# Projection tile order and the interleaving plan for the mixer phase

A Trainium2 kernel in raw Bass, reviewed for correctness before it was run.

## The reference

~~~python
import math
import jax, jax.numpy as jnp
from jax import lax
import numpy as np
D_MODEL = 1024
BATCH = 1
SEQ = 1024
DEPTH = 1
CTX_LEN = 256
GRID_W = 64
D_MIX = D_MODEL
D_LRU = D_MIX // 2
LRU_BLOCKS = 8
LRU_BLOCK_W = D_LRU // LRU_BLOCKS
CONV_W = 4
LRU_C = 8.0
GLA_HEADS = 4
D_GLA_V = D_MIX - D_LRU
D_GLA_K = D_GLA_V // 2
GLA_DK = D_GLA_K // GLA_HEADS
GLA_DV = D_GLA_V // GLA_HEADS
GATE_RANK = 16
GATE_TAU = 16.0
GLA_CHUNK = 64
N_EXPERTS = 32
TOP_K = 4
D_EXPERT = D_MODEL
SWIGLU_LIMIT = 7.0
SWIGLU_ALPHA = 1.702
MOE_BLOCK = 128
N_MOD = 6
DEEPNORM_ALPHA = (2.0 * DEPTH) ** 0.25
DEEPNORM_BETA = (8.0 * DEPTH) ** -0.25
LN_EPS = 1e-5
RMS_EPS = 1e-6
SPLIT_SIZES = (D_LRU, D_LRU, D_GLA_K, D_GLA_K, D_GLA_V, D_GLA_V, GATE_RANK)
D_IN = sum(SPLIT_SIZES)
SPLIT_POINTS = tuple(sum(SPLIT_SIZES[:i + 1]) for i in range(len(SPLIT_SIZES) - 1))
kernel_name = "hymba_rglru_gla_moe_dit_layer"
f32 = jnp.float32
def layer_norm(x, g, b):
    xf = x.astype(f32)
    mu = xf.mean(-1, keepdims=True)
    var = jnp.square(xf - mu).mean(-1, keepdims=True)
    return ((xf - mu) * lax.rsqrt(var + LN_EPS) * g.astype(f32) + b.astype(f32)).astype(x.dtype)
def ada_mod(cvec, w, b):
    m = jax.nn.silu(cvec) @ w + b
    return jnp.split(m[..., None, :], N_MOD, axis=-1)
def modulate(x, shift, scale):
    return x * (1.0 + scale) + shift
def centred_dwconv(u, w, b):
    pad_l = CONV_W // 2
    pad_r = CONV_W - 1 - pad_l
    L = u.shape[-2]
    up = jnp.pad(u, [(0, 0)] * (u.ndim - 2) + [(pad_l, pad_r), (0, 0)])
    out = b
    for tap in range(CONV_W):
        out = out + up[..., tap:tap + L, :] * w[tap]
    return out
def to_col_major(t, rows):
    B_, L, C = t.shape
    return t.reshape(B_, rows, GRID_W, C).transpose(0, 2, 1, 3).reshape(B_, L, C)
def from_col_major(t, rows):
    B_, L, C = t.shape
    return t.reshape(B_, GRID_W, rows, C).transpose(0, 2, 1, 3).reshape(B_, L, C)
def _linear_combine(left, right):
    a_l, b_l = left
    a_r, b_r = right
    return a_l * a_r, a_r * b_l + b_r
def rglru_scan(u, h0, w_a, b_a, w_x, b_x, lam):
    B_, L, _ = u.shape
    ub = u.reshape(B_, L, LRU_BLOCKS, LRU_BLOCK_W)
    r = jax.nn.sigmoid(jnp.einsum('blnc,ncd->blnd', ub, w_a).reshape(B_, L, D_LRU) + b_a)
    i = jax.nn.sigmoid(jnp.einsum('blnc,ncd->blnd', ub, w_x).reshape(B_, L, D_LRU) + b_x)
    log_a = (-LRU_C * jax.nn.softplus(-lam.astype(f32))) * r.astype(f32)
    a = jnp.exp(log_a)
    b = jnp.sqrt(-jnp.expm1(2.0 * log_a)) * (i * u).astype(f32)
    b = b.at[:, 0].add(a[:, 0] * h0)
    _, h = lax.associative_scan(_linear_combine, (a, b), axis=1)
    return h
def gla_chunked(q, k, v, log_alpha, s0):
    B_, H, L, _ = q.shape
    n = L // GLA_CHUNK
    def chunks(t):
        return t.astype(f32).reshape(B_, H, n, GLA_CHUNK, t.shape[-1])
    qc, kc, vc, lac = chunks(q), chunks(k), chunks(v), chunks(log_alpha)
    bcum = jnp.cumsum(lac, axis=-2)
    btot = bcum[..., -1:, :]
    q_dec = qc * jnp.exp(bcum)
    k_dec = kc * jnp.exp(-bcum)
    k_end = kc * jnp.exp(btot - bcum)
    mask = jnp.tril(jnp.ones((GLA_CHUNK, GLA_CHUNK), dtype=bool))
    scores = jnp.where(mask, jnp.einsum('bhnik,bhnjk->bhnij', q_dec, k_dec), 0.0)
    o_intra = jnp.einsum('bhnij,bhnjv->bhniv', scores, vc)
    chunk_kv = jnp.einsum('bhnjk,bhnjv->bhnkv', k_end, vc)
    decay_tot = jnp.exp(btot[..., 0, :])
    def step(s, inp):
        dec, kv = inp
        return dec[..., None] * s + kv, s
    s_final, s_starts = lax.scan(step, s0, (jnp.moveaxis(decay_tot, 2, 0), jnp.moveaxis(chunk_kv, 2, 0)))
    s_starts = jnp.moveaxis(s_starts, 0, 2)
    o_inter = jnp.einsum('bhnik,bhnkv->bhniv', q_dec, s_starts)
    o = (o_intra + o_inter).reshape(B_, H, L, GLA_DV)
    return o, s_final
def mix_stream(u, rows, lru_init, gla_init, w_in, conv_w, conv_b, lru_wa, lru_ba, lru_wx, lru_bx,
               lru_lam, gla_wa, gla_ba):
    B_, L, _ = u.shape
    proj = u @ w_in
    x_lru, gate_lru, q, k, v, g, a_low = jnp.split(proj, SPLIT_POINTS, axis=-1)
    if rows is None:
        x_lru = centred_dwconv(x_lru, conv_w, conv_b)
    else:
        x_lru = centred_dwconv(x_lru.reshape(B_, rows, GRID_W, D_LRU), conv_w, conv_b).reshape(B_, L, D_LRU)
        q, k, v, a_low = (to_col_major(t, rows) for t in (q, k, v, a_low))
    def heads(t):
        return t.reshape(B_, L, GLA_HEADS, -1).transpose(0, 2, 1, 3)
    qh = heads(q) * (GLA_DK ** -0.5)
    kh = heads(k)
    vh = heads(v)
    lru_states, gla_states, h_dirs, o_dirs = [], [], [], []
    for d in range(2):
        xs = x_lru if d == 0 else jnp.flip(x_lru, 1)
        h = rglru_scan(xs, lru_init[d], lru_wa[d], lru_ba[d], lru_wx[d], lru_bx[d], lru_lam[d])
        lru_states.append(h[:, -1])
        h_dirs.append(h if d == 0 else jnp.flip(h, 1))
        la = heads(jax.nn.log_sigmoid((a_low @ gla_wa[d] + gla_ba[d]).astype(f32)) / GATE_TAU)
        seqs = (qh, kh, vh, la) if d == 0 else tuple(jnp.flip(t, 2) for t in (qh, kh, vh, la))
        o, s = gla_chunked(*seqs, gla_init[d])
        gla_states.append(s)
        o_dirs.append(o if d == 0 else jnp.flip(o, 2))
    h_lru = h_dirs[0] + h_dirs[1]
    o_gla = (o_dirs[0] + o_dirs[1]).transpose(0, 2, 1, 3).reshape(B_, L, D_GLA_V)
    if rows is not None:
        o_gla = from_col_major(o_gla, rows)
    return (h_lru, gate_lru, o_gla, g), jnp.stack(lru_states), jnp.stack(gla_states)
def merge_heads(h_lru, gate_lru, o_gla, g, gla_norm_g, w_out):
    y_lru = h_lru * jax.nn.gelu(gate_lru.astype(f32))
    B_, L, _ = o_gla.shape
    oh = o_gla.reshape(B_, L, GLA_HEADS, GLA_DV)
    oh = oh * lax.rsqrt(jnp.mean(jnp.square(oh), -1, keepdims=True) + RMS_EPS)
    y_gla = oh.reshape(B_, L, D_GLA_V) * gla_norm_g.astype(f32) * jax.nn.silu(g.astype(f32))
    y = jnp.concatenate([y_lru, y_gla], axis=-1).astype(w_out.dtype)
    return y @ w_out
def moe_ffn(h, w_router, b_router, w_gate, b_gate, w_up, b_up, w_down, b_down):
    B_, L, D = h.shape
    xt = h.reshape(-1, D)
    T = xt.shape[0]
    logits = (xt @ w_router + b_router).astype(f32)
    top_v, top_i = lax.top_k(logits, TOP_K)
    top_w = jax.nn.softmax(top_v, axis=-1)
    n_assign = T * TOP_K
    expert_flat = top_i.reshape(-1)
    token_flat = jnp.arange(n_assign, dtype=jnp.int32) // TOP_K
    w_flat = top_w.reshape(-1)
    order = jnp.argsort(expert_flat)
    e_sorted = expert_flat[order]
    counts = jnp.bincount(expert_flat, length=N_EXPERTS)
    starts = jnp.cumsum(counts) - counts
    padded = (counts + MOE_BLOCK - 1) // MOE_BLOCK * MOE_BLOCK
    pad_ends = jnp.cumsum(padded)
    pad_starts = pad_ends - padded
    rank = jnp.arange(n_assign, dtype=jnp.int32) - starts[e_sorted]
    dest = pad_starts[e_sorted] + rank
    n_blocks = -(-(n_assign + N_EXPERTS * (MOE_BLOCK - 1)) // MOE_BLOCK)
    n_rows = n_blocks * MOE_BLOCK
    row_token = jnp.zeros((n_rows,), jnp.int32).at[dest].set(token_flat[order])
    row_weight = jnp.zeros((n_rows,), f32).at[dest].set(w_flat[order])
    block_expert = jnp.minimum(
        jnp.searchsorted(pad_ends, jnp.arange(n_blocks, dtype=jnp.int32) * MOE_BLOCK, side='right'),
        N_EXPERTS - 1)
    def expert_block(args):
        tok, e = args
        xb = xt[tok]
        gate = jnp.minimum(xb @ w_gate[e] + b_gate[e], SWIGLU_LIMIT)
        up = jnp.clip(xb @ w_up[e] + b_up[e], -SWIGLU_LIMIT, SWIGLU_LIMIT)
        act = (up + 1.0) * gate * jax.nn.sigmoid(SWIGLU_ALPHA * gate)
        return act @ w_down[e] + b_down[e]
    y_rows = lax.map(expert_block, (row_token.reshape(n_blocks, MOE_BLOCK), block_expert))
    y_rows = y_rows.reshape(n_rows, D) * row_weight[:, None].astype(y_rows.dtype)
    y = jnp.zeros_like(xt).at[row_token].add(y_rows.astype(xt.dtype))
    return y.reshape(B_, L, D)
def setup_inputs(seed: int = 0) -> dict:
    key = jax.random.key(seed)
    ks = jax.random.split(key, 32)
    nrm = lambda k, shape, s: jax.random.normal(k, shape, f32) * s
    a_init = jax.random.uniform(ks[13], (DEPTH, 2, D_LRU), f32, 0.9, 0.999)
    root = a_init ** (1.0 / LRU_C)
    lru_lam = jnp.log(root) - jnp.log1p(-root)
    return {
        "x": nrm(ks[0], (BATCH, SEQ, D_MODEL), 1.0),
        "c": nrm(ks[1], (BATCH, D_MODEL), 1.0),
        "ctx": nrm(ks[2], (BATCH, CTX_LEN, D_MODEL), 1.0),
        "c_ctx": nrm(ks[3], (D_MODEL,), 1.0),
        "w_ada": nrm(ks[4], (DEPTH, D_MODEL, N_MOD * D_MODEL), 0.5 * D_MODEL ** -0.5),
        "b_ada": nrm(ks[5], (DEPTH, N_MOD * D_MODEL), 0.02),
        "w_in": nrm(ks[6], (DEPTH, D_MODEL, D_IN), D_MODEL ** -0.5),
        "conv_w": nrm(ks[7], (DEPTH, CONV_W, D_LRU), CONV_W ** -0.5),
        "conv_b": nrm(ks[8], (DEPTH, D_LRU), 0.02),
        "lru_wa": nrm(ks[9], (DEPTH, 2, LRU_BLOCKS, LRU_BLOCK_W, LRU_BLOCK_W), LRU_BLOCK_W ** -0.5),
        "lru_ba": nrm(ks[10], (DEPTH, 2, D_LRU), 0.02),
        "lru_wx": nrm(ks[11], (DEPTH, 2, LRU_BLOCKS, LRU_BLOCK_W, LRU_BLOCK_W), LRU_BLOCK_W ** -0.5),
        "lru_bx": nrm(ks[12], (DEPTH, 2, D_LRU), 0.02),
        "lru_lam": lru_lam,
        "gla_wa": nrm(ks[14], (DEPTH, 2, GATE_RANK, D_GLA_K), GATE_RANK ** -0.5),
        "gla_ba": nrm(ks[15], (DEPTH, 2, D_GLA_K), 0.1),
        "gla_norm_g": 1.0 + nrm(ks[16], (DEPTH, D_GLA_V), 0.02),
        "w_out": nrm(ks[17], (DEPTH, D_MIX, D_MODEL), DEEPNORM_BETA * D_MIX ** -0.5),
        "ln1_g": 1.0 + nrm(ks[18], (DEPTH, D_MODEL), 0.02),
        "ln1_b": nrm(ks[19], (DEPTH, D_MODEL), 0.02),
        "w_router": nrm(ks[20], (DEPTH, D_MODEL, N_EXPERTS), D_MODEL ** -0.5),
        "b_router": nrm(ks[21], (DEPTH, N_EXPERTS), 0.01),
        "w_gate": nrm(ks[22], (DEPTH, N_EXPERTS, D_MODEL, D_EXPERT), D_MODEL ** -0.5),
        "b_gate": nrm(ks[23], (DEPTH, N_EXPERTS, D_EXPERT), 0.02),
        "w_up": nrm(ks[24], (DEPTH, N_EXPERTS, D_MODEL, D_EXPERT), D_MODEL ** -0.5),
        "b_up": nrm(ks[25], (DEPTH, N_EXPERTS, D_EXPERT), 0.02),
        "w_down": nrm(ks[26], (DEPTH, N_EXPERTS, D_EXPERT, D_MODEL), DEEPNORM_BETA * D_EXPERT ** -0.5),
        "b_down": nrm(ks[27], (DEPTH, N_EXPERTS, D_MODEL), 0.02),
        "ln2_g": 1.0 + nrm(ks[28], (DEPTH, D_MODEL), 0.02),
        "ln2_b": nrm(ks[29], (DEPTH, D_MODEL), 0.02),
    }
def reference(x, c, ctx, c_ctx, w_ada, b_ada, w_in, conv_w, conv_b, lru_wa, lru_ba, lru_wx, lru_bx,
              lru_lam, gla_wa, gla_ba, gla_norm_g, w_out, ln1_g, ln1_b, w_router, b_router, w_gate,
              b_gate, w_up, b_up, w_down, b_down, ln2_g, ln2_b):
    B_ = x.shape[0]
    rows = x.shape[1] // GRID_W
    zero_lru = jnp.zeros((2, B_, D_LRU), f32)
    zero_gla = jnp.zeros((2, B_, GLA_HEADS, GLA_DK, GLA_DV), f32)
    for l in range(DEPTH):
        sh1, sc1, g1, sh2, sc2, g2 = ada_mod(c, w_ada[l], b_ada[l])
        sh1c, sc1c, g1c, sh2c, sc2c, g2c = ada_mod(c_ctx[None], w_ada[l], b_ada[l])
        mix_params = (w_in[l], conv_w[l], conv_b[l], lru_wa[l], lru_ba[l], lru_wx[l], lru_bx[l],
                      lru_lam[l], gla_wa[l], gla_ba[l])
        raw_ctx, lru_ctx_state, gla_ctx_state = mix_stream(
            modulate(ctx, sh1c, sc1c), None, zero_lru, zero_gla, *mix_params)
        raw_lat, _, _ = mix_stream(
            modulate(x, sh1, sc1), rows, lru_ctx_state, gla_ctx_state, *mix_params)
        y = merge_heads(*raw_lat, gla_norm_g[l], w_out[l])
        x = layer_norm(DEEPNORM_ALPHA * x + g1 * y, ln1_g[l], ln1_b[l])
        moe_params = (w_router[l], b_router[l], w_gate[l], b_gate[l], w_up[l], b_up[l], w_down[l], b_down[l])
        x = layer_norm(DEEPNORM_ALPHA * x + g2 * moe_ffn(modulate(x, sh2, sc2), *moe_params),
                       ln2_g[l], ln2_b[l])
        if l < DEPTH - 1:
            y_c = merge_heads(*raw_ctx, gla_norm_g[l], w_out[l])
            ctx = layer_norm(DEEPNORM_ALPHA * ctx + g1c * y_c, ln1_g[l], ln1_b[l])
            ctx = layer_norm(DEEPNORM_ALPHA * ctx + g2c * moe_ffn(modulate(ctx, sh2c, sc2c), *moe_params),
                             ln2_g[l], ln2_b[l])
    return x
_drawn_inputs = setup_inputs
def setup_inputs(seed=0):
    import zlib
    import numpy as np
    out = dict(_drawn_inputs(seed))
    spreads = {}
    factors = {'ctx': 4.037,
     'conv_b': 3.101,
     'lru_ba': 64.0,
     'lru_bx': 119.883,
     'gla_wa': 4.223,
     'gla_ba': 8.0,
     'gla_norm_g': 37.414,
     'b_router': 32.773,
     'b_gate': 31.714,
     'b_up': 43.958,
     'b_down': 8.0,
     'ln2_g': 7.34,
     'ln2_b': 21.507}
    for name, (base, spread) in spreads.items():
        noise = np.random.default_rng([zlib.crc32(name.encode()), seed]).standard_normal(out[name].shape)
        drawn = base * np.exp(spread * noise) if base else spread * noise
        out[name] = __import__('jax').numpy.asarray(drawn.astype(out[name].dtype))
    for name, factor in factors.items():
        out[name] = (out[name] * factor).astype(out[name].dtype)
    return out
~~~

## The kernel before

This version passed the check below.

Parts that the change does not touch are left out, as marked.

~~~python
import math
from contextlib import ExitStack
import concourse.bass as bass
from concourse import mybir
ALU = mybir.AluOpType
ACT = mybir.ActivationFunctionType
AX_X = mybir.AxisListType.X
F32 = mybir.dt.float32
I32 = mybir.dt.int32
U32 = mybir.dt.uint32
P = 128
BANK = 512
ds = bass.ds
class Chain:
    def __init__(self, eng, sem):
        self.eng, self.sem, self.n = eng, sem, 0
    def link(self, ins):
        self.n += 1
        ins.then_inc(self.sem, 1)
        self.eng.wait_ge(self.sem, self.n)
def layer(nc, x, c, ctx, c_ctx, w_ada, b_ada, w_in, conv_w, conv_b, lru_wa, lru_ba, lru_wx, lru_bx,
          lru_lam, gla_wa, gla_ba, gla_norm_g, w_out, ln1_g, ln1_b, w_router, b_router, w_gate,
          b_gate, w_up, b_up, w_down, b_down, ln2_g, ln2_b, out):
    SEQ, D = x.shape[1], x.shape[2]
    CTX = ctx.shape[1]
    L = SEQ + CTX
    GRID_W = 64
    ROWS = SEQ // GRID_W
    KD = D // P
    NT, NTC = SEQ // P, CTX // P
    D_LRU = conv_w.shape[2]
    JL = D_LRU // P
    DK, DV = 64, 128
    HEADS = (D - D_LRU) // DV
    PAIRS = HEADS // 2
    RANK = gla_wa.shape[2]
    CH = 64
    NCH, NCHC = SEQ // CH, CTX // CH
    NE, TOPK = w_router.shape[2], 4
    ALPHA = 2.0 ** 0.25
    LN_EPS, RMS_EPS = 1e-5, 1e-6
    LIMIT, SWIGLU = 7.0, 1.702
    HT, QR = 64, 32
    QW = D // 4
    MAXJ = NE - 1 + SEQ * TOPK // P
    OUTER, INNER = 16, 4
    assert OUTER * INNER >= MAXJ + 1
    JOBS = OUTER * INNER
    JW = JOBS + 4
    GUP, DNP = 8, 4
    NC = 8
    J_TYP, J_ORD, J_E, J_FIRST, J_LIVE, J_NJ, J_STORED, J_THREE = range(8)
    TROWS = OUTER * INNER + 4
    NOTOKEN = 1 << 20
    segs_all = [(0, 512), (512, 1024), (1024, L)]
    segs_lat = segs_all[:2]
    h2_dram = nc.dram_tensor("h2_rows", [SEQ, D], F32).ap()
    acc_dram = nc.dram_tensor("stream_rows", [SEQ, D], F32).ap()
    tab_dram = nc.dram_tensor("job_table", [P, NC], I32).ap()
    ctxs = ExitStack()
    with ctxs:
        def sb(name, shape, dt=F32):
            return ctxs.enter_context(nc.sbuf_tensor(name, shape, dt))
        def sem(name):
            return ctxs.enter_context(nc.semaphore(name))
# ... lines 66 to 77 left out
        C_C, C_CTX, C_BADA, C_CONVW, C_CONVB = 0, 8, 16, 32, 48
        C_BA, C_BX, C_LAM, C_GBA, C_GN, NPAR = 52, 60, 68, 76, 80, 84
        AW = 45056
# ... lines 81 to 94 left out
        O_YT, O_XL, O_QT, O_KT, O_V, O_AL, O_U, O_L, O_W, O_Z = (
            0, 8192, 13312, 15360, 17920, 23040, 24320, 34560, 39680, 42752)
        YT = reg(O_YT, KD, SEQ)
        XL = reg(O_XL, JL, L)
        QT = reg(O_QT, PAIRS, SEQ)
        KT = reg(O_KT, PAIRS, L)
        V = reg(O_V, NT + NTC, HEADS * DV)
        AL = reg(O_AL, L)
        wada1 = [reg(off, 2, 4 * BANK) for off in (0, 4096, O_U, O_U + 4096)]
        AS = 2 * P
# ... lines 105 to 108 left out
        xin = reg(O_QT, NT + NTC, D)
        uT = reg(O_U, KD, L)
        wv = reg(4096, KD, BANK)
        WRING = 3
        wring = [reg(O_W + 1024 * s, KD, P) for s in range(WRING)]
        lA, lB, lC, lT = (reg(O_L + L * i, L) for i in range(4))
        lH = YT[:, 0:JL]
        gelu_ = reg(O_L + 4096, 2, BANK)
        gLA = reg(O_XL, 2, L)
        gMask = reg(O_XL + 3 * L, L)
        gZ = [gLA, reg(O_W, 2, L)]
        gBC = [reg(O_XL + 2 * L, L), reg(AW - L, L)]
        gQ = [reg(off, 2, SEQ) for off in (O_L, O_W)]
        gK = [reg(off + 2048, 2, SEQ) for off in (O_L, O_W)]
        NSLOT = 2 + NCH
        gKT = reg(O_U, 2, NT + NTC, P)
        gS = reg(O_U + 2560, 2, NSLOT, DV)
        gSc = reg(O_U + 7168, 2, 2, 2, P)
        gN = reg(O_U + 8192, NT, 2, P)
        wout = reg(O_XL, KD, D)
        O_X1 = 24576
        X1 = reg(O_X1, NT, D)
        o = O_X1 + 8192
        xres = reg(o, 2, D); o += 2048
        ybuf = reg(o, 2, D); o += 2048
        h2b = reg(o, 2, D); o += 2048
        h2T = reg(o, KD, P); o += 1024
        ln1r = reg(o, 2, D); o += 2048
        wrt = reg(o, KD, NE); o += 256
        o += 2048
        O_RT = o
        o = O_X1 + 18432
        OH = reg(o, NT, TOPK, NE); o += 1024
        Mx = reg(o, NT, NE); o += 256
        Mc = reg(o, NT, NE); o += 256
        lgt = reg(o, NT, NE); o += 256
        mx8 = reg(o, NT, 8); o += 64
        ix8 = reg(o, NT, 8).bitcast(U32); o += 64
        ixf = reg(o, NT, 8); o += 64
        ev = reg(o, NT, TOPK); o += 32
        iot = reg(o, NE); o += 32
        assert o <= AW
        o = 18432
        tmpO = reg(o, NT, TOPK, NE); o += 1024
        Gx = reg(o, NT, NE); o += 256
        rt = reg(o, 16, NE); o += 512
        pos, posi = reg(o, NT, TOPK), reg(o + 32, NT, TOPK).bitcast(I32); o += 64
        slotf, jobf = reg(o, NT, TOPK), reg(o + 32, NT, TOPK); o += 64
        loi, hii = reg(o, NT, TOPK).bitcast(I32), reg(o + 32, NT, TOPK).bitcast(I32); o += 64
        empty = reg(o, 4, JOBS); o += 4 * JOBS
        over = reg(o, NT, NE); o += 256
        first_is = reg(o, NT, P); o += NT * P
        spread4 = reg(o, P); o += P
        quarter_of = reg(o, 4); o += 4
        chunk0 = reg(o, 1); o += 1
        rank0 = reg(o, NT); o += NT
        first4 = reg(o, 4); o += 4
        first_id = reg(o, 4); o += 4
        assert o <= 24576
        slot_is = reg(O_X1, NT, TOPK, P)
        job_is = reg(O_X1 + 4096, NT, TOPK, JOBS, 2)
        lw = lruw[:, :, :].rearrange("p a b -> p (a b)")
        topw = lw[:, 512:544].rearrange("p (t k) -> p t k", t=NT)
        id1 = lw[:, 544:576].rearrange("p (t k) -> p t k", t=NT)
        sidx, sidxq = lw[:, 612:613].bitcast(U32), lw[:, 614:615].bitcast(U32)
        wcol, wcolq = lw[:, 616:617], lw[:, 618:619]
        brt = lw[:, 640:672]
        ioti2 = lw[:, 672:704].bitcast(I32)
        tokid = lw[:, 704:736].bitcast(I32).rearrange("p (t k) -> p t k", t=NT)
        tok1 = lw[:, 736:737].bitcast(I32)
        iota_i = lw[:, 768:896].bitcast(I32)
        o = 1024
        rows2 = lw[:, o:o + 8 * JOBS].rearrange("p (h j a) -> p h j a", h=4, a=2); o += 8 * JOBS
        row_w = lw[:, 0:4 * JW].rearrange("p (h j) -> p h j", h=4)
        tok_f = lw[:, o:o + 4 * JW].bitcast(I32).rearrange("p (h j) -> p h j", h=4); o += 4 * JW
        assert o <= 2048
        CW = D // 4
        tok_g = reg(O_X1 + 18432, 4, JW).bitcast(I32)
        gidx = lw[:, 1808:1812].bitcast(U32)
        slots = masks[:, 0, :].bitcast(F32)
        jobcol = masks[:, 1, 0:JOBS].bitcast(F32)
        tabc = small[:, 32:32 + NC].bitcast(I32)
        st, mv = small[:, 0:12], small[:, 12:14]
        ln_sum, ln_neg, ln_sq, ln_std, ln_r = (small[:, c:c + NT] for c in (16, 24, 40, 48, 56))
        fmask = reg(AW - P, P)
        eps_ln, eps_rms = sb("eps_ln", [P, 1]), sb("eps_rms", [P, 1])
        csil = sb("csil", [P, KD, 2])
        wa_sb = sb("wa_sb", [P, 2, 2 * P])
        decay = sb("decay", [P, 2, 2, NCH + NCHC])
        ssq, rr = par[:, C_BADA:C_BADA + 2 * NT], par[:, C_C:C_C + 2 * NT]
        ring = [reg(2048 * q, 2, D) for q in range(GUP + DNP)]
        o = O_X1 + 8192
        xg = reg(o, D); o += 1024
        xT = reg(o, KD, P); o += 1024
        gb = reg(o, D); o += 1024
        ub = reg(o, D); o += 1024
        sg = reg(o, D); o += 1024
        aT = reg(o, KD, P); o += 1024
        yb = reg(o, D); o += 1024
        ebias = reg(o, 3, D); o += 3072
        assert o <= AW
        xacc = reg(16384, 2, D)
        brow = adarow[0:1, 0:3, :].rearrange("p a b -> p (a b)")
        mod2 = ada1[:, :, :, :].rearrange("p a b c -> p (a b c)")[:, 0:2 * KD].rearrange("p (s k) -> p s k", s=2)
        fin = reg(0, NT, D)
        ln2r = reg(8192, 2, D)
        lnx = reg(10240, 2, D)
        EARLY = 4
        last_is = reg(O_X1 + 4096, EARLY, P)
        last_tok = lw[:, 620:621]
        psall = ctxs.enter_context(nc.psum_tensor("psall", [P, 8 * BANK], F32))
        ps = [psall[:, i * BANK:(i + 1) * BANK] for i in range(8)]
        psG, psU = psall[:, 0:2 * BANK], psall[:, 2 * BANK:4 * BANK]
        psT, psY = psall[:, 4 * BANK:6 * BANK], psall[:, 6 * BANK:8 * BANK]
        FULL = [(0, P, 0, 0, D)]
        HALF = [(HT * j, HT * j + HT, 0, BANK * j, BANK) for j in range(2)]
        QUARTER = [(QR * j, QR * j + QR, BANK, QW * j, QW) for j in range(4)]
        JOB_KINDS = {4: (FULL, 0, D), 3: (HALF + QUARTER, 0, BANK + QW), 2: (HALF, 0, BANK), 1: (QUARTER, BANK, BANK + QW)}
        QUARTER_AT = {1: 0, 3: HT}
        settled = sem("settled")
        var_ready, std_ready = sem("var_ready"), sem("std_ready")
        vch, ach, pch = sem("vector_chain"), sem("scalar_chain"), sem("pool_chain")
        const_ready = sem("const_ready")
        d_par, d_lruw, d_bada, d_wv = sem("d_par"), sem("d_lruw"), sem("d_bada"), sem("d_wv")
        d_wada = [sem(f"d_wada{i}") for i in range(4)]
        d_adaw, ada2_mm, arow1_out, arow1_ready, ada_summed = (
            sem("d_adaw"), sem("ada2_mm"), sem("arow1_out"), sem("arow1_ready"), sem("ada_summed"))
        d_x = [sem(f"d_x{i}") for i in range(3)]
        d_win = [sem(f"d_win{i}") for i in range(WRING)]
        par_turned, par_ready, cs_ready = sem("par_turned"), sem("par_ready"), sem("cs_ready")
        ada_used, ada1_ready, adarow_done = sem("ada_used"), sem("ada1_ready"), sem("adarow_done")
        x_turned, uT_act, uT_dve = sem("x_turned"), sem("uT_act"), sem("uT_dve")
        proj_done, proj_act, proj_dve, conv_started = sem("proj_done"), sem("proj_act"), sem("proj_dve"), sem("conv_started")
        lru_mm, lru_sig, lru_exp, lru_b2, lru_sqrt, lru_ix, lru_done, cl_ready = (
            sem("lru_mm"), sem("lru_sig"), sem("lru_exp"), sem("lru_b2"), sem("lru_sqrt"), sem("lru_ix"),
            sem("lru_done"), sem("cl_ready"))
        lru_cb, gated = sem("lru_cb"), sem("gated")
        z_mm, z_min, z_abs, z_log, cum_step, ends_in = (
            sem("z_mm"), sem("z_min"), sem("z_abs"), sem("z_log"), sem("cum_step"), sem("ends_in"))
        eq_act, ends_exp, qk_decayed = sem("eq_act"), sem("ends_exp"), sem("qk_decayed")
        ke_turned, ke_ready, kv_mm, s_ready, gla_const = (
            sem("ke_turned"), sem("ke_ready"), sem("kv_mm"), sem("s_ready"), sem("gla_const"))
        sc_mm, sc_ready, o_mm, ssq_ready, rms_root, rr_ready, on_act, on_dve, on_turned, gla_done = (
            sem("sc_mm"), sem("sc_ready"), sem("o_mm"), sem("ssq_ready"), sem("rms_root"), sem("rr_ready"),
            sem("on_act"), sem("on_dve"), sem("on_turned"), sem("gla_done"))
        d_wout, d_ln1 = sem("d_wout"), sem("d_ln1")
        d_xres = [sem("d_xres0"), sem("d_xres1")]
        out_mm, y_gated, x1_ready, h2_ready, h2_stored, h2_turned, h2T_ready, logit_mm = (
            sem("out_mm"), sem("y_gated"), sem("x1_ready"), sem("h2_ready"), [sem("h2_stored0"), sem("h2_stored1")],
            sem("h2_turned"), sem("h2T_ready"), sem("logit_mm"))
        d_rt, sel_ready, rank_mm = sem("d_rt"), sem("sel_ready"), sem("rank_mm")
        list_in, list_mm, list_ready, half_mm = sem("list_in"), sem("list_mm"), sem("list_ready"), sem("half_mm")
        x_scaled, x_stored = sem("x_scaled"), [sem("x_stored0"), sem("x_stored1")]
        iota_ready, top_exp_in, top_exp, tab_stored, tab_ready = (
            sem("iota_ready"), sem("top_exp_in"), sem("top_exp"), sem("tab_stored"), sem("tab_ready"))
        tab_col, moe_clear, mod_turned = sem("tab_col"), sem("moe_clear"), sem("mod_turned")
        y_biased, w_now = sem("y_biased"), sem("w_now")
        d_gu = [sem(f"d_gu{q}") for q in range(GUP)]
        d_dn = [sem(f"d_dn{q}") for q in range(DNP)]
        d_bias, d_bdn, bias_spread, bdn_spread = sem("d_bias"), sem("d_bdn"), sem("bias_spread"), sem("bdn_spread")
        gu_used, dn_used, gu_free = sem("gu_used"), sem("dn_used"), sem("gu_free")
        xg_ready, xT_ready = sem("xg_ready"), sem("xT_ready")
        g_biased, sg_ready, u_clipped, ug_ready, act_ready = (
            sem("g_biased"), sem("sg_ready"), sem("u_clipped"), sem("ug_ready"), sem("act_ready"))
        act_turned, aT_act, aT_dve = sem("act_turned"), sem("aT_act"), sem("aT_dve")
        y_dve, y_stored, yq_stored, yb_free = sem("y_dve"), sem("y_stored"), sem("yq_stored"), sem("yb_free")
        gidx_ready, sidx_ready = sem("gidx_ready"), sem("sidx_ready")
        d_fin = [sem(f"d_fin{t}") for t in range(NT)]
        d_ln2, ln2_scaled, fin_ready, fin_stored = (
            sem("d_ln2"), sem("ln2_scaled"), sem("fin_ready"), sem("fin_stored"))
        row_mid, row_sq = sem("row_mid"), sem("row_sq")
        JB = 5
        CQ, CK, CV = 2 * D_LRU, 2 * D_LRU + PAIRS * P, 2 * D_LRU + 2 * PAIRS * P
        CG = CV + HEADS * DV
        CA = CG + HEADS * DV
        jobs = []
        tiles = [("conv", j, j * P, P) for j in range(JL)]
        tiles += [("k", j, CK + j * P, P) for j in range(PAIRS)]
        tiles += [("alow", 0, CA, RANK)]
        tiles += [("q", j, CQ + j * P, P) for j in range(PAIRS)]
        tiles += [("gate", j, D_LRU + j * P, P) for j in range(JL)]
        tiles += [("g", j, CG + j * P, P) for j in range(HEADS)]
        for n, (kind, j, c0, w) in enumerate(tiles):
            if n == JL:
                jobs += [("v", T, None, None) for T in range(NT + NTC)]
            for s in (segs_all if kind in ("conv", "k", "alow") else segs_lat):
                jobs.append((kind, j, s, n))
        by_act = [k in ("gate", "g") or (k == "v" and j % 2 == 0) for k, j, _, _ in jobs]
        counts, freed = [0, 0], []
        for a in by_act:
            counts[0 if a else 1] += 1
            freed.append((0 if a else 1, counts[0 if a else 1]))
        NPA, NPV = counts
        job_of = {(k, j, s): i for i, (k, j, s, _) in enumerate(jobs)}
        plan, at_job, at_ada, NADA = [("job", i) for i in range(3)], 3, 0, 16
        for lstep in range(2 * JL):
            plan += [("gate_r", lstep), ("job", at_job), ("ada", at_ada), ("job", at_job + 1), ("gate_i", lstep),
                     ("decay", lstep), ("job", at_job + 2), ("ada", at_ada + 1), ("job", at_job + 3), ("scan", lstep)]
            at_job += 4
            at_ada += 2
        plan.append(("ada", NADA))
        prep = [("z", 0), ("z", 1), ("zln", 0), ("zln", 1), ("cum", 0), ("cum", 1), ("eqk", 0), ("gqk", 0), ("eqk", 1),
                ("gqk", 1)]
        for i in range(at_job, len(jobs)):
            plan.append(("job", i))
            if prep:
                plan.append(prep.pop(0))
        assert not prep and at_ada == NADA
        last_tile = {n: i for i, (_, _, _, n) in enumerate(jobs) if n is not None}
        def arena_rev(ap, n):
            return ap[:, n - 1::-1]
        def uT_in(n):
            v = ps[4 + n % 4]
            return v[:, :].rearrange("p (i w r) -> p w i r", i=4, r=4) if n < 16 else v[:, 0:CTX]
        def uT_out(n):
            if n >= 16:
                return uT[:, n % 8, SEQ:L]
            return uT[:, n % 8, BANK * (n // 8):BANK * (n // 8 + 1)].rearrange("p (w i r) -> p w i r", i=4, r=4)
        def grid_half(ap, seg):
            w0, w1 = seg[0] // ROWS, seg[1] // ROWS
            return ap.rearrange("p (r w) -> p w r", w=GRID_W)[:, w0:w1, :]
        def grid_cols(ap, w0, w1):
            return ap.rearrange("p (r w) -> p w r", w=GRID_W)[:, w0:w1, :]
        def half(ap):
            return ap[:, :].rearrange("p (w r) -> p w r", r=ROWS)
        order = [[NCH + i for i in range(NCHC)] + list(range(NCH)),
                 [NCH + NCHC - 1 - i for i in range(NCHC)] + list(range(NCH))[::-1]]
        def slot(n):
            return n % 2 if n < NCHC else 2 + n - NCHC
        NS = NCHC + NCH
        def settle(eng):
            eng.sem_inc(settled, 1)
        KEY_GROUPS = [(0, [(0, t) for t in range(4)]), (1, [(0, t) for t in range(4, 8)]),
                      (2, [(0, 8), (0, 9), (1, 8), (1, 9)]), (3, [(1, t) for t in range(4)]),
                      (0, [(1, t) for t in range(4, 8)])]
        STATE_GROUPS = [list(range(8)), list(range(8, 16)), list(range(16, NS - 1))]
        def state_at(pr, g, d, n):
            before_ = 2 * sum(len(m) for m in STATE_GROUPS[:g]) + d * len(STATE_GROUPS[g])
            return 2 * pr * (NS - 1) + before_ + STATE_GROUPS[g].index(n) + 1
        def chunked(ap):
            return ap.rearrange("p (a b i) -> p b a i", a=4, b=KD)
        def natural(ap):
            return ap.rearrange("p (b a i) -> p b a i", a=4, b=KD)
        def o_at(T, h):
            return ps[4 + 2 * h + T // 4][:, (T % 4) * P:(T % 4 + 1) * P]
        def total(T):
            return psall[:, 2 * T * BANK:(2 * T + 2) * BANK] if T < EARLY else fin[:, T]
        block = ctxs.enter_context(nc.Block())
        @block.sync
        def _(sp):
            wada_v = w_ada[0].rearrange("(k p) n -> p k n", p=P)
            for j in range(4):
                sp.dma_start(wada1[j], wada_v[:, 2 * j:2 * j + 2, 0:4 * BANK]).then_inc(d_wada[j], 16)
            x_v = x[0].rearrange("(i r s w) d -> s i w r d", i=4, r=4, s=2)
            def grid_columns(s):
                for i in range(4):
                    sp.dma_start(xin[:, 4 * s + i], x_v[s, i]).then_inc(d_x[s], 16)
            win_v = w_in[0].rearrange("(k p) n -> p k n", p=P)
            def proj_tile(n):
                _, _, c0, w = tiles[n]
                if n >= WRING:
                    sp.wait_ge(proj_done, last_tile[n - WRING] + 1)
                sp.dma_start(wring[n % WRING][:, :, 0:w], win_v[:, :, c0:c0 + w]).then_inc(d_win[n % WRING], 16)
            def ada_piece(i):
                if i:
                    sp.wait_ge(ada_summed, i)
                c0 = 2 * D + i * AS
                sp.dma_start(wada2, wada_v[:, :, c0:c0 + AS]).then_inc(d_adaw, 16)
            grid_columns(0)
            proj_tile(0)
            grid_columns(1)
            sp.dma_start(xin[:, 8:10], ctx[0].rearrange("(t p) d -> p t d", p=P)).then_inc(d_x[2], 16)
            for n in range(1, WRING):
                proj_tile(n)
            sp.wait_ge(const_ready, 2)
            for d in range(2):
                for g, w in ((0, lru_wa), (1, lru_wx)):
                    for h in range(2):
                        q = (d * 2 + g) * JL
                        sp.dma_start(lruw[64 * h:64 * h + 64, q:q + JL, 64 * h:64 * h + 64],
                                     w[0, d].rearrange("(j h) c e -> h c j e", h=2)[h]).then_inc(d_lruw, 16)
            ada_piece(0)
            sp.wait_ge(arow1_out, 1)
            sp.dma_start(ada_flat, b_ada[0:1, 2 * D:6 * D].partition_broadcast(P).rearrange("p a n -> p (a n)")).then_inc(d_bada, 16)
            for j in range(4):
                sp.dma_start(wa_sb[32 * j:32 * j + RANK, :, :], gla_wa[0].rearrange("d r n -> r d n")).then_inc(d_lruw, 16)
            sp.wait_ge(ada_used, 1)
            sp.dma_start(wv, win_v[:, :, CV:CV + BANK]).then_inc(d_wv, 16)
            at_tile = WRING
            for what, i in plan:
                if what == "ada" and i + 1 < NADA:
                    ada_piece(i + 1)
                if what == "job" and at_tile < len(tiles) and i == last_tile[at_tile - WRING]:
                    proj_tile(at_tile)
                    at_tile += 1
            assert at_tile == len(tiles)
            sp.wait_ge(ke_turned, 10)
            sp.dma_start(wout, w_out[0].rearrange("(k p) n -> p k n", p=P)).then_inc(d_wout, 16)
            sp.wait_ge(gla_done, 32)
            sp.wait_ge(gla_done, 4)
            sp.dma_start(xres[:, 0], x[0, 0:P, :]).then_inc(d_xres[0], 16)
            for i, v in enumerate((ln1_g, ln1_b)):
                sp.dma_start(ln1r[:, i], v.partition_broadcast(P).rearrange("p a n -> p (a n)")).then_inc(d_ln1, 16)
            sp.dma_start(wrt, w_router[0].rearrange("(k p) e -> p k e", p=P)).then_inc(d_rt, 16)
            sp.dma_start(brt, b_router.partition_broadcast(P).rearrange("p a n -> p (a n)")).then_inc(d_rt, 16)
            def gu_pieces(e, u):
                for q in range(GUP):
                    if u is not None:
                        sp.wait_ge(gu_used, GUP * u + (q + 1))
                    w_v = (w_gate, w_up)[q % 2][0].rearrange("e (q c p) n -> e q p c n", c=2, p=P)[:, q // 2]
                    sp.dma_start(ring[q], w_v[ds(e, 1)].rearrange("a p c n -> p (a c) n")).then_inc(d_gu[q], 16)
            for t in range(NT + 1):
                if t == NT:
                    sp.wait_ge(out_mm, 2 * NT)
                    gu_pieces(0, None)
                if t < NT:
                    if t >= 2:
                        sp.wait_ge(x1_ready, t - 1)
                    if t:
                        sp.dma_start(xres[:, t % 2], x[0, t * P:(t + 1) * P, :]).then_inc(d_xres[t % 2], 16)
                if t >= 1:
                    sp.wait_ge(h2_ready, t)
                    sp.dma_start(h2_dram[(t - 1) * P:t * P, :], h2b[:, (t - 1) % 2]).then_inc(h2_stored[(t - 1) % 2], 16)
                    sp.wait_ge(x_scaled, t)
                    sp.dma_start(acc_dram[(t - 1) * P:t * P, :], xacc[:, (t - 1) % 2]).then_inc(x_stored[(t - 1) % 2], 16)
            sp.wait_ge(x1_ready, NT)
            sp.wait_ge(tab_col, 1)
            sp.dma_start(tab_dram, tabc).then_inc(tab_stored, 16)
            sp.wait_ge(tab_stored, 16)
            sp.dma_start(tab[0:1, :], tab_dram[0:TROWS].rearrange("a b -> (a b)").unsqueeze(0)).then_inc(tab_ready, 16)
            sp.wait_ge(tab_ready, 16)
            def dn_pieces(e, u):
                for q in range(DNP):
                    sp.wait_ge(dn_used, DNP * u + (q + 1))
                    w_v = w_down[0].rearrange("e (q c p) n -> e q p c n", c=2, p=P)[:, q]
                    sp.dma_start(ring[GUP + q], w_v[ds(e, 1)].rearrange("a p c n -> p (a c) n")).then_inc(d_dn[q], 16)
            def bias_rows(e):
                for g, b_v in enumerate((b_gate, b_up)):
                    sp.dma_start(brow[:, g * D:(g + 1) * D], b_v[0][ds(e, 1)]).then_inc(d_bias, 16)
            def down_row(e):
                sp.dma_start(brow[:, 2 * D:3 * D], b_down[0][ds(e, 1)]).then_inc(d_bdn, 16)
            for b in range(2):
                sp.wait_ge(x_stored[b], 8 * NT)
            sp.wait_ge(moe_clear, 1)
            bias_rows(0)
            with sp.Fori(0, OUTER) as o4:
                live = sp.value_load(tab[0:1, ds(o4 * (INNER * NC) + J_LIVE, 1)], min_val=0, max_val=1)
                with sp.If(live > 0):
                    with sp.Fori(0, INNER) as i4:
                        u = o4 * INNER + i4
                        nxt = sp.value_load(tab[0:1, ds(u * NC + (2 * NC + J_FIRST), 1)], min_val=0, max_val=1)
                        with sp.If(nxt > 0):
                            e = sp.value_load(tab[0:1, ds(u * NC + (2 * NC + J_E), 1)], min_val=0, max_val=NE - 1)
                            spread = sp.value_load(tab[0:1, ds(u * NC + (NC + J_ORD), 1)], min_val=16, max_val=16 * NE)
                            sp.wait_ge(bias_spread, spread)
                            settle(sp)
                            bias_rows(e)
                            gu_pieces(e, u)
                        now = sp.value_load(tab[0:1, ds(u * NC + (NC + J_FIRST), 1)], min_val=0, max_val=1)
                        with sp.If(now > 0):
                            ed = sp.value_load(tab[0:1, ds(u * NC + (NC + J_E), 1)], min_val=0, max_val=NE - 1)
                            with sp.If(u > 0):
                                spread = sp.value_load(tab[0:1, ds(u * NC + J_ORD, 1)], min_val=16, max_val=16 * NE)
                                sp.wait_ge(bdn_spread, spread)
                                settle(sp)
                            down_row(ed)
                            dn_pieces(ed, u)
                        sp.nop()
                    sp.nop()
            njobs = sp.value_load(tab[0:1, J_NJ:J_NJ + 1], min_val=SEQ * TOPK // P, max_val=MAXJ)
            others = sp.value_load(tab[0:1, ds(njobs * NC + J_STORED, 1)], min_val=16, max_val=16 * P)
            sp.wait_ge(gu_used, njobs * GUP)
            settle(sp)
            for i, v in enumerate((ln2_g, ln2_b)):
                sp.dma_start(ln2r[:, i], v.partition_broadcast(P).rearrange("p a n -> p (a n)")).then_inc(d_ln2, 16)
            sp.wait_ge(y_stored, others)
            settle(sp)
            for t in range(EARLY):
# ... lines 487 to 577 left out
        def _(pe):
# ... lines 579 to 623 left out
            def decay_logits(pr, d):
# ... lines 625 to 628 left out
                else:
                    pe.wait_ge(adarow_done, NADA)
                    pe.wait_ge(lru_sig, 12 * JL)
                    e, cnt = freed[job_of["alow", 0, segs_all[2]]]
                    pe.wait_ge((proj_act, proj_dve)[e], cnt)
                for b, (s0, s1) in enumerate(segs_all):
                    pe.matmul(ps[JB + b][:, 0:s1 - s0], wa_sb[:, d, pr * P:(pr + 1) * P], AL[:, s0:s1],
                              start=True, stop=True).then_inc(z_mm, 1)
            for what, i in plan:
                if what in ("gate_r", "gate_i"):
                    g, (j, d) = what == "gate_i", (i // 2, i % 2)
# ... lines 640 to 643 left out
                    for b, (s0, s1) in enumerate(segs_all):
# ... lines 645 to 648 left out
                        pe.matmul(ps[JB + b][:, 0:s1 - s0], lruw[:, (d * 2 + g) * JL + j, :], XL[:, j, s0:s1],
                                  start=True, stop=True).then_inc(lru_mm, 1)
                if what == "ada":
                    if i == 0:
                        continue
# ... lines 654 to 658 left out
                if what == "z":
                    decay_logits(0, i)
                if what != "job" or i < 3:
                    continue
                kind, j, seg, n = jobs[i]
# ... lines 664 to 670 left out
                else:
                    w = tiles[n][3]
                    if i == 0 or jobs[i - 1][3] != n:
                        pe.wait_ge(d_win[n % WRING], 16 * (n // WRING + 1))
# ... lines 675 to 817 left out
            pe.wait_ge(gla_done, 4)
            pe.wait_ge(adarow_done, NADA + 1)
            for q in range(2 * KD):
                mm = pe.transpose(ps[6][:, 2 * NE + 2 * q:2 * NE + 2 * q + 2],
# ... lines 822 to 906 left out
        def _(act):
# ... lines 908 to 949 left out
            def decays(pr, d):
# ... lines 951 to 955 left out
                act.activation(gLA[:, d], gLA[:, d], ACT.Exp, scale=1.0 / 16).then_inc(ends_exp, 1)
                act.activation(decay[:, pr, d], decay[:, pr, d], ACT.Exp, scale=1.0 / 16).then_inc(ends_exp, 1)
            act.wait_ge(cl_ready, 2)
            for what, i in plan:
                if what == "z":
                    if i == 0:
# ... lines 962 to 967 left out
                if what == "eqk":
                    decays(0, i)
                    continue
                if what in ("ada", "cum", "gqk"):
                    continue
                if what in ("gate_r", "gate_i"):
# ... lines 974 to 980 left out
                    for b, (s0, s1) in enumerate(segs_all):
                        act.wait_ge(lru_mm, 3 * (2 * i + g) + b + 1)
                        act.activation((lB, lC)[g][:, s0:s1], ps[JB + b][:, 0:s1 - s0], ACT.Sigmoid,
                                       bias=par[:, (C_BA, C_BX)[g] + d * JL + j:(C_BA, C_BX)[g] + d * JL + j + 1]).then_inc(lru_sig, 1)
                elif what == "decay":
                    j, d = i // 2, i % 2
                    act.wait_ge(lru_sig, 6 * i + 6)
                    act.activation(lA, lB, ACT.Exp, scale=cl[:, d * JL + j:d * JL + j + 1]).then_inc(lru_exp, 1)
                    act.wait_ge(lru_exp, 2 * i + 1)
                    act.activation(lB, lB, ACT.Tanh, scale=ncl[:, d * JL + j:d * JL + j + 1]).then_inc(lru_exp, 1)
                elif what == "scan":
                    act.wait_ge(lru_b2, i + 1)
                    act.activation(lB, lB, ACT.Sqrt).then_inc(lru_sqrt, 1)
# ... lines 994 to 1137 left out
        def _(dve):
# ... lines 1139 to 1184 left out
            def cumulate(pr, d):
# ... lines 1186 to 1200 left out
                if pr:
                    dve.wait_ge(ke_turned, 5 * pr)
                dve.tensor_copy(decay[:, pr, d].unsqueeze(2), btot).then_inc(ends_in, 1)
                dve.tensor_tensor(ke3, btot.to_broadcast([P, NS, CH]), bc3, ALU.subtract).then_inc(ends_in, 1)
            def decayed(pr, d):
# ... lines 1206 to 1212 left out
            nconv = 0
            for what, i in plan:
                if what == "ada":
                    if i:
                        dve.wait_ge(ada2_mm, i)
                        cols = slice((i - 1) * AS, i * AS)
                        dve.tensor_tensor(ada_flat[:, cols], ps[7][:, CTX:CTX + AS], ada_flat[:, cols], ALU.add).then_inc(adarow_done, 1)
                    if i < NADA:
                        if i == 0:
                            dve.wait_ge(const_ready, 3)
# ... lines 1223 to 1230 left out
                    else:
                        dve.wait_ge(adarow_done, NADA)
                        dve.tensor_scalar(adarow[:, 2], adarow[:, 2], 1.0, None, ALU.add).then_inc(adarow_done, 1)
                if what == "z":
# ... lines 1235 to 1241 left out
                if what == "gqk":
                    decayed(0, i)
                if what == "decay":
                    dve.wait_ge(lru_exp, 2 * i + 1)
                    link(dve.tensor_tensor(lT, lA, lA, ALU.mult))
                    dve.wait_ge(lru_exp, 2 * i + 2)
                    dve.scalar_tensor_tensor(out=lB, in0=lT, scalar=1.0, in1=lB, op0=ALU.add,
                                             op1=ALU.mult).then_inc(lru_b2, 1)
                elif what == "scan":
                    j, d = i // 2, i % 2
                    dve.wait_ge(lru_ix, i + 1)
# ... lines 1253 to 1263 left out
                    else:
# ... lines 1265 to 1267 left out
                        dve.wait_ge(lru_done, i + 1)
                if what != "job":
                    continue
                kind, j, seg, n = jobs[i]
# ... lines 1272 to 1313 left out
            def states(pr, g, d):
                dve.wait_ge(kv_mm, 6 * pr + 2 * g + d + 1)
                for n in STATE_GROUPS[g]:
# ... lines 1317 to 1323 left out
                    else:
                        dve.wait_ge(s_ready, state_at(pr, g - (n == STATE_GROUPS[g][0]), d, n - 1))
                        dve.scalar_tensor_tensor(out=gS[:, d, slot(n + 1), :], in0=gS[:, d, slot(n), :],
                                                 scalar=decay[:, pr, d, chn:chn + 1], in1=pk, op0=ALU.mult,
                                                 op1=ALU.add).then_inc(s_ready, 1)
            def causal(pr, T):
# ... lines 1330 to 1342 left out
            def gate_outputs(pr):
                for T in range(NT):
                    dve.wait_ge(on_turned, NT * pr + 4 * (T // 4) + 4)
                    for h in range(2):
                        H = 2 * pr + h
# ... lines 1348 to 1377 left out
            dve.wait_ge(gla_done, 32)
            dve.wait_ge(adarow_done, NADA + 1)
            nstat = [0]
            def stats(v):
# ... lines 1382 to 1527 left out
            U = small[:, 16:32]
# ... lines 1529 to 1678 left out
        def _(pool):
# ... lines 1680 to 1702 left out
            for i in range(2 * JL):
                pool.wait_ge(lru_sig, 6 * i + 6)
                pool.tensor_tensor(lC, lC, XL[:, i // 2], ALU.mult).then_inc(lru_ix, 1)
            pool.wait_ge(adarow_done, NADA + 1)
            for t in range(NT):
                pool.wait_ge(x1_ready, t + 1)
# ... lines 1709 to 1820 left out
_INS = ['x', 'c', 'ctx', 'c_ctx', 'w_ada', 'b_ada', 'w_in', 'conv_w', 'conv_b', 'lru_wa', 'lru_ba', 'lru_wx', 'lru_bx',
        'lru_lam', 'gla_wa', 'gla_ba', 'gla_norm_g', 'w_out', 'ln1_g', 'ln1_b', 'w_router', 'b_router', 'w_gate',
        'b_gate', 'w_up', 'b_up', 'w_down', 'b_down', 'ln2_g', 'ln2_b']
def kernel(**inputs):
# ... lines 1825 to 1830 left out
    for name in _INS:
        a = _np.ascontiguousarray(inputs[name])
        arrays[f"in_{name}_dram"] = a
        args.append(nc.dram_tensor(f"in_{name}_dram", a.shape, _mybir.dt.from_np(a.dtype), kind="ExternalInput").ap())
    args.append(nc.dram_tensor("out_dram", inputs["x"].shape, _mybir.dt.float32, kind="ExternalOutput").ap())
# ... lines 1836 to 1839 left out
~~~

## The change

The input-projection stage is rescheduled. The `g` (SiLU gate) tiles now come before the `gate` (GELU) tiles, so work that does not depend on the RG-LRU result can fill the end of the LRU phase. Five projection jobs instead of three are issued before the first LRU gate step. In each LRU step the second modulation piece moves behind both trailing jobs, so the tensor engine has more queued work while the vector and scalar engines run the recurrence.

~~~diff
--- before.py
+++ after.py
@@ -285,10 +285,10 @@
         tiles = [("conv", j, j * P, P) for j in range(JL)]
         tiles += [("k", j, CK + j * P, P) for j in range(PAIRS)]
         tiles += [("alow", 0, CA, RANK)]
         tiles += [("q", j, CQ + j * P, P) for j in range(PAIRS)]
+        tiles += [("g", j, CG + j * P, P) for j in range(HEADS)]
         tiles += [("gate", j, D_LRU + j * P, P) for j in range(JL)]
-        tiles += [("g", j, CG + j * P, P) for j in range(HEADS)]
         for n, (kind, j, c0, w) in enumerate(tiles):
             if n == JL:
                 jobs += [("v", T, None, None) for T in range(NT + NTC)]
             for s in (segs_all if kind in ("conv", "k", "alow") else segs_lat):
@@ -299,12 +299,12 @@
             counts[0 if a else 1] += 1
             freed.append((0 if a else 1, counts[0 if a else 1]))
         NPA, NPV = counts
         job_of = {(k, j, s): i for i, (k, j, s, _) in enumerate(jobs)}
-        plan, at_job, at_ada, NADA = [("job", i) for i in range(3)], 3, 0, 16
+        plan, at_job, at_ada, NADA = [("job", i) for i in range(5)], 5, 0, 16
         for lstep in range(2 * JL):
             plan += [("gate_r", lstep), ("job", at_job), ("ada", at_ada), ("job", at_job + 1), ("gate_i", lstep),
-                     ("decay", lstep), ("job", at_job + 2), ("ada", at_ada + 1), ("job", at_job + 3), ("scan", lstep)]
+                     ("decay", lstep), ("job", at_job + 2), ("job", at_job + 3), ("ada", at_ada + 1), ("scan", lstep)]
             at_job += 4
             at_ada += 2
         plan.append(("ada", NADA))
         prep = [("z", 0), ("z", 1), ("zln", 0), ("zln", 1), ("cum", 0), ("cum", 1), ("eqk", 0), ("gqk", 0), ("eqk", 1),
~~~

## The check

The check is the build for the chip, then a run in the instruction-level simulator with its race detector on. The run must end, and the outputs must be finite and agree with the reference within bounds. The ways it can end:

A. it passes
B. a data race: two accesses to the same memory (SBUF, PSUM or DRAM) that nothing orders, a PSUM bank conflict among them
C. a semaphore race: a wait that different increments can meet, or an increment or clear that is not ordered with a wait and can change what the wait sees
D. deadlock or hang: instructions wait on each other for ever, whether the build finds the cycle, the simulator stops, or the run times out
E. NaN or inf turns up in an output or on the way
F. wrong values: finite, but they differ from the reference by more than the check allows
G. a read of memory that was never written or still holds another tile's data, or an access out of bounds
H. the build refuses the kernel: no space, an operand or instruction that the hardware rules do not allow, or a check of the builder such as low-precision accumulation
I. the chip stops the program with an error

## The review, before the run

**Job numbering.** The jobs are conv 0–11, v 12–21, k 22–27, alow 28–30 and q 31–34. Before the change gate was 35–42 and g 43–50; now g is 35–42 and gate 43–50. The plan emits 5 + 8·4 = 37 jobs, then 37–50. That is 14 jobs for 10 `prep` entries, so `assert not prep` holds. `at_ada` still reaches 16. `freed`, `job_of`, `last_tile`, `NPA` and `NPV` are derived from the new list.

**PE and the two extra early jobs.** `if what != "job" or i < 3: continue` still matches jobs 0–2, which are emitted ahead of the loop. Jobs 3 and 4 now run before `gate_r 0`. If job i uses bank i % JB, they land in banks 3 and 4. Bank 4 also carried `uT_in` (`ps[4 + n % 4]`). Job 2 consumes all eight K slices of the context segment, the last `uT` tiles. PE has therefore waited for those evacuations before job 4. Their weights, tile 1, are loaded before SP enters the plan.

**SP order.** Tile loads fire at `i == last_tile[at_tile - WRING]`; the values are 2, 5, 8, 11, 24, 27, 30, 32, 34, 36, … Tile 9 (g0) loads at job 30, ahead of job 35. `ada_piece(i+1)` waits for `ada_summed`, which DVE raises at the same plan position. Every wait seen points to the same or an earlier plan position, so no cycle appears.

**Bank 7.** LRU gates use columns 0–255 and ada uses `CTX:CTX+AS`. The Trainium skill's PSUM page says engines collide by bank and quadrant, so disjoint columns do not help. The protection must be `lru_sig` before the ada matmul and `adarow_done` before the next gate matmul. The sequence gate_r, ada 2l, gate_i, ada 2l+1 is unchanged; only a projection job outside bank 7 moved. Counts keyed by step or ada index remain right. The job waits on `freed[i-5]` could not have supplied this ordering before.

**g inside LRU step 7.** Jobs 35 and 36 sit between `decay 7` and `scan 7`. ACT evacuates them, presumably into `YT[:, JL+j]`, words 4096–8191. That space was `wv`, last read by v job 21; `proj_done` for job 35 orders the write behind it. `lH` is 0–4095 and is disjoint. The LRU scratch at `O_L` is not touched unless the g path borrows a temporary there.

**gate after g.** `gelu_` is `O_L+4096..5119` and overlaps `lT` (`O_L+3840..5119`), so gate must follow the recurrence. Job 43 is well after `scan 7`. Jobs 43–50 now overlap `eqk`/`gqk`, which write `gQ[0]`/`gK[0]` at `O_L..O_L+4095`, ending where `gelu_` begins. The parity of 35 and 43 is the same, so a buffer index on `i % 2` would not shift. ACT waiting on `gated` refers to DVE work two jobs earlier.

**Least trusted place.** On ACT, `("z", 0)` used to follow gate job 35 and now precedes every gate job. If the only ACT wait for the end of the recurrence sat in the gate branch, z could overwrite LRU buffers too early. The z branch has its own `if i == 0:` guard, which is where such a wait would stand. PE's `decay_logits` separately waits for `lru_sig` 12·JL and for the alow evacuation through `freed`. The opposite danger is a shared gate/g branch waiting for all of `lru_done`. At job 35 that would stall ACT ahead of its own `scan 7` Sqrt. The g result has no need of that wait.

**LRU inputs.** Step l needs conv tile l//2, and 5+4l jobs precede it, always enough.

**After the plan.** The job total and the 21 ACT-freed jobs are the same. The last five banks are still released by ACT. `gKT`, `gS` and `gZ[1]` reuse `uT` and `wring` space only behind the PE's final job.

**Numerics and build.** No instruction, shape or dtype in the shown code changes, and results do not depend on tile order. Extra activation-table switches cost time only.

Chances: A 87%, B 5%, C 1%, D 4%, E 0.5%, F 1.5%, G 0.5%, H 0.3%, I 0.2%.

Forecast: A

## The result

The version passed the check. It also gave the right result on a Trainium2 chip.

## An earlier try

An earlier version of this change deadlocked:

~~~text
DeadlockException: Deadlock detected!
simulate(): machine quiescent with 17 timeline(s) still parked — deadlock:
  core 0 I-1208: parked on SemWait { wait: SyncWait { sync_type: semaphore, id: 119, ant_name: Some("ada_summed"), wait_mode: sem_ge_imm, wait_value: Some(16), wait_reg: None }, receive_overhead_ns: 12 }
  core 0 I-137: parked on SemWait { wait: SyncWait { sync_type: semaphore, id: 135, ant_name: Some("proj_done"), wait_mode: sem_ge_imm, wait_value: Some(39), wait_reg: None }, receive_overhead_ns: 0 }
  core 0 I-3587: parked on SemWait { wait: SyncWait { sync_type: semaphore, id: 145, ant_name: Some("lru_done"), wait_mode: sem_ge_imm, wait_value: Some(8), wait_reg: None }, receive_overhead_ns: 8 }
  core 0 I-3589: parked on DeviceAcquire { device: Engine { engine: Activation, component: WAIT_STAGE }, role: OTHER, parts: DeviceParts { mask: 65535, mode: 0 } }
  core 0 I-4651: parked on SemWait { wait: SyncWait { sync_type: semaphore, id: 136, ant_name: Some("proj_act"), wait_mode: sem_ge_imm, wait_value: Some(6), wait_reg: None }, receive_overhead_ns: 7 }
[cut]
~~~

From that version to this one:

~~~diff
--- before.py
+++ after.py
@@ -280,36 +280,36 @@
         JB = 5
         CQ, CK, CV = 2 * D_LRU, 2 * D_LRU + PAIRS * P, 2 * D_LRU + 2 * PAIRS * P
         CG = CV + HEADS * DV
         CA = CG + HEADS * DV
         jobs = []
         tiles = [("conv", j, j * P, P) for j in range(JL)]
         tiles += [("k", j, CK + j * P, P) for j in range(PAIRS)]
         tiles += [("alow", 0, CA, RANK)]
         tiles += [("q", j, CQ + j * P, P) for j in range(PAIRS)]
+        tiles += [("g", j, CG + j * P, P) for j in range(HEADS)]
         tiles += [("gate", j, D_LRU + j * P, P) for j in range(JL)]
-        tiles += [("g", j, CG + j * P, P) for j in range(HEADS)]
         for n, (kind, j, c0, w) in enumerate(tiles):
             if n == JL:
                 jobs += [("v", T, None, None) for T in range(NT + NTC)]
             for s in (segs_all if kind in ("conv", "k", "alow") else segs_lat):
                 jobs.append((kind, j, s, n))
         by_act = [k in ("gate", "g") or (k == "v" and j % 2 == 0) for k, j, _, _ in jobs]
         counts, freed = [0, 0], []
         for a in by_act:
             counts[0 if a else 1] += 1
             freed.append((0 if a else 1, counts[0 if a else 1]))
         NPA, NPV = counts
         job_of = {(k, j, s): i for i, (k, j, s, _) in enumerate(jobs)}
         plan, at_job, at_ada, NADA = [("job", i) for i in range(5)], 5, 0, 16
         for lstep in range(2 * JL):
             plan += [("gate_r", lstep), ("job", at_job), ("ada", at_ada), ("job", at_job + 1), ("gate_i", lstep),
-                     ("decay", lstep), ("job", at_job + 2), ("ada", at_ada + 1), ("job", at_job + 3), ("scan", lstep)]
+                     ("decay", lstep), ("job", at_job + 2), ("job", at_job + 3), ("ada", at_ada + 1), ("scan", lstep)]
             at_job += 4
             at_ada += 2
         plan.append(("ada", NADA))
         prep = [("z", 0), ("z", 1), ("zln", 0), ("zln", 1), ("cum", 0), ("cum", 1), ("eqk", 0), ("gqk", 0), ("eqk", 1),
                 ("gqk", 1)]
         for i in range(at_job, len(jobs)):
             plan.append(("job", i))
             if prep:
                 plan.append(prep.pop(0))
~~~

## Which parts matter

Each of these was run through the same check:

- the change without its part at lines 289 to 290 (from `tiles += [("gate", j, D_LRU + j * P, P) for j in range(JL)]`) of the kernel before: deadlocked ("DeadlockException: Deadlock detected! / simulate(): machine quiescent with 17 timeline(s) still parked — deadlock: /   core 0 I-1208: parked on SemWait { wait: SyncWait { sync_type: semaphore, id: 119, ant_name: Some("ada_summed"), wait_mode: sem_ge_imm, wait_value: Some(16), wait_reg: None }, receive_overhead_ns: 12 }")
- the change without its part at lines 303 to 306 (from `plan, at_job, at_ada, NADA = [("job", i) for i in range(3)], 3, 0, 16`) of the kernel before: passed the check

## Why

**Which jobs land inside the last LRU step.** With five jobs issued up front, LRU step l emits jobs 5+4l to 8+4l, so step 7 emits 33, 34, 35 and 36. Jobs 35 and 36 fall between `("decay", 7)` and `("scan", 7)`. With three up-front jobs, step 7 ended at job 34 and job 35 came after the last scan. Jobs 35 and 36 are the first tile listed after `q`, so the tile order decides what runs there.

**The slip that breaks it.** If that tile is `gate`, the kernel deadlocks. The earlier try had five jobs, `gate` before `g`, and the old `ada` position. Its dump fits one cycle.

- One instruction waits for `lru_done` at 8, and the entry two numbers later waits for the Activation engine. This fits ACT at gate job 35. In plan order that is before ACT's `act.activation(lB, lB, ACT.Sqrt).then_inc(lru_sqrt, 1)` of `scan` 7.
- Another waits for `proj_act` at 6. ACT frees five `v` jobs (even T of ten), so the sixth is job 35. This fits DVE at job 35, before its own `scan` 7.
- The eighth `lru_done` belongs to `scan` 7, since there are 2·JL = 8 scans. Both engines stand in front of the work that would release them.
- The rest is backlog. `ada_piece` on SP never waits for `ada_summed` above 15, so the wait for 16 fits PE at `("ada", 16)`. DVE would release it at `("ada", 15)`, which lies behind job 35. SP's wait for `proj_done` at 39 is for job 38, which PE has not reached.

The engine names and the increments of `lru_done` and `ada_summed` are inferred, because those lines are left out.

**Why the gate tile has to wait.** `gelu_ = reg(O_L + 4096, 2, BANK)` covers words 4096 to 5119 from `O_L`. The scratch `lT` covers 3840 to 5119. The recurrence also writes `lH = YT[:, 0:JL]`, which the reference multiplies by GELU of the gate. With these buffers some wait on the recurrence is needed. The wait in the dump is for all eight scans, so with it the tile must come after `scan` 7.

**Why this version holds.** `tiles += [("g", j, CG + j * P, P) for j in range(HEADS)]` now comes first, so jobs 35 and 36 are `g` and the gates are jobs 43 to 50. The pass shows that the `g` path does not wait for the whole recurrence. The run with the tile swap left out deadlocked. The run with only the tile swap passed. So the swap is what allows five early jobs.

**The `ada` move.** The order `gate_r`, ada 2l, `gate_i`, ada 2l+1 is unchanged, so bank 7 alternates as before between gate logits (columns 0 to 255) and `ps[7][:, CTX:CTX+AS]`. In both orders ada 15 follows job 35. The run without the swap had the new position and still deadlocked, so the move did not cure the earlier try.

**Later buffers.** `gqk` 0 now follows job 44. The body of `decayed` is left out; if it writes within `gQ[0]` and `gK[0]`, it stays in words 0 to 4095 from `O_L`. `gelu_` starts at 4096, so it stays clear. `("z", 0)` now precedes every gate job. The race detector found nothing, but the guard on ACT is left out.

**Not settled.** Five jobs without the `ada` move, or the move alone, each with the new tile order: not run.

## On a chip

The chip run gave the right result, so for that run nothing is left open about values or hanging. The dump's cycle comes from program order and semaphore counts in the code, not from timing. Whether the new plan is faster is shown by nothing here.

## The review in hindsight

The forecast was right. The deciding steps were the count "Jobs 35 and 36 sit between `decay 7` and `scan 7`" and the overlap of `gelu_` with `lT`, from which it concluded "so gate must follow the recurrence. Job 43 is well after `scan 7`." It also described the stall of the earlier try: "At job 35 that would stall ACT ahead of its own `scan 7` Sqrt." That is the stall of the earlier try, with the gate tile in that place.

Two small weaknesses remain. It raised the stall only for a branch shared by both kinds, and did not say outright that five early jobs with the old tile order must hang, although its own numbers pointed to a hang or a race there. It also saw only ACT's side. The dump's wait for `proj_act` at 6 suggests that DVE was held at job 35 as well, ahead of the scan that raises `lru_done`. The first suspicion under its least trusted place, z running too early on ACT, did not come true.

## What to carry to other kernels

When several engines walk one interleaved plan, changing the number of early jobs shifts every later job against the phase steps. Recount which job now lies in front of the last step of each phase, and check whether any engine's part of that job waits for a semaphore that this step raises. Check tile order and job count together: here the tile swap alone passed, the new plan without the swap deadlocked, and both together passed.
